# A change to a kernel

A Trainium2 kernel in raw Bass. Each change is traced through the code before it is run; then its result is given, and at the end why.

## The inputs

From the reference program:

~~~python
D_MODEL = 1024
BATCH = 1
SEQ = 2048
DEPTH = 1
CHUNK = 64
N_MIXERS = 4
EXPAND = 2
D_INNER = EXPAND * D_MODEL
EPS = 1e-6
CONV_K = 31
FOX_HEAD_DIM = 128
FOX_HEADS = D_INNER // FOX_HEAD_DIM
QUERY_BLOCK = 128
GLA_HEADS = 4
GLA_KEY_DIM = D_INNER // 2
GLA_DK = GLA_KEY_DIM // GLA_HEADS
GLA_DV = D_INNER // GLA_HEADS
GLA_GATE_RANK = 16
GLA_GATE_NORM = 16.0
LRU_CONV_K = 4
LRU_BLOCKS = 16
LRU_BLOCK_W = D_INNER // LRU_BLOCKS
LRU_C = 8.0
kernel_name = "hybrid_interleaved_conv_fox_gla_rglru"
_drawn_inputs = setup_inputs
def setup_inputs(seed: int = 0) -> dict:
    key = jax.random.key(seed)
    ks = iter(jax.random.split(key, 40))
    f32 = jnp.float32
    def nrm(shape, scale):
        return jax.random.normal(next(ks), shape, f32) * scale
    def gain(shape):
        return 1.0 + nrm(shape, 0.01)
    n0, n1, n2, n3 = _count(0), _count(1), _count(2), _count(3)
    E, D = D_INNER, D_MODEL
    a0 = jax.random.uniform(next(ks), (n3, E), f32, 0.9, 0.999)
    s = a0 ** (1.0 / LRU_C)
    lam = jnp.log(s) - jnp.log1p(-s)
    return {
        "x": nrm((BATCH, SEQ, D), 1.0),
        "norm_g": gain((DEPTH, D)),
        "final_g": gain((D,)),
        "conv_w_in": nrm((n0, D, 3 * E), D ** -0.5),
        "conv_w_dw": nrm((n0, CONV_K, E), CONV_K ** -0.5),
        "conv_b_dw": nrm((n0, E), 0.02),
        "conv_ln_g": gain((n0, E)),
        "conv_ln_b": nrm((n0, E), 0.02),
        "conv_w_out": nrm((n0, E, D), E ** -0.5),
        "fox_w_in": nrm((n1, D, 4 * E + FOX_HEADS), D ** -0.5),
        "fox_b_f": 2.0 + nrm((n1, FOX_HEADS), 0.5),
        "fox_w_out": nrm((n1, E, D), E ** -0.5),
        "gla_w_in": nrm((n2, D, 2 * GLA_KEY_DIM + 2 * E), D ** -0.5),
        "gla_w_g1": nrm((n2, D, GLA_GATE_RANK), D ** -0.5),
        "gla_w_g2": nrm((n2, GLA_GATE_RANK, GLA_KEY_DIM), GLA_GATE_RANK ** -0.5),
        "gla_b_g": nrm((n2, GLA_KEY_DIM), 0.02),
        "gla_gn_g": gain((n2, GLA_DV)),
        "gla_w_out": nrm((n2, E, D), E ** -0.5),
        "lru_w_in": nrm((n3, D, 2 * E), D ** -0.5),
        "lru_w_conv": nrm((n3, LRU_CONV_K, E), LRU_CONV_K ** -0.5),
        "lru_b_conv": nrm((n3, E), 0.02),
        "lru_w_a": nrm((n3, LRU_BLOCKS, LRU_BLOCK_W, LRU_BLOCK_W), LRU_BLOCK_W ** -0.5),
        "lru_b_a": nrm((n3, E), 0.02),
        "lru_w_x": nrm((n3, LRU_BLOCKS, LRU_BLOCK_W, LRU_BLOCK_W), LRU_BLOCK_W ** -0.5),
        "lru_b_x": nrm((n3, E), 0.02),
        "lru_lam": lam,
        "lru_w_out": nrm((n3, E, D), E ** -0.5),
    }
def setup_inputs(seed=0):
    import zlib
    import numpy as np
    out = dict(_drawn_inputs(seed))
    spreads = {}
    factors = {'norm_g': 24.663,
     'final_g': 200.0,
     'conv_b_dw': 46.43,
     'conv_ln_g': 200.0,
     'conv_ln_b': 129.333}
    for name, (base, spread) in spreads.items():
        noise = np.random.default_rng([zlib.crc32(name.encode()), seed]).standard_normal(out[name].shape)
        drawn = base * np.exp(spread * noise) if base else spread * noise
        out[name] = __import__('jax').numpy.asarray(drawn.astype(out[name].dtype))
    for name, factor in factors.items():
        out[name] = (out[name] * factor).astype(out[name].dtype)
    return out
~~~

## The kernel

This version passes the check below. Parts that the changes do not touch are left out, as marked.

~~~python
from contextlib import ExitStack
import concourse.bass as bass
from concourse import mybir
P = 128
SEQ = 2048
D = 1024
E = 2048
TAPS = 31
EPS = 1e-6
BLOCKS = E // P
KD = D // P
HALF = SEQ // 2
BANK = 512
TILES = SEQ // P
HALF_TILES = HALF // P
XG = 4
X_GROUPS = TILES // XG
GATELESS = (0, 1, 3, 5)
RAMP = 6
CHUNKS = 3 * BLOCKS
POOL_TAPS = 12
DVE_TAPS = TAPS - POOL_TAPS
POOL_ADDS = POOL_TAPS - 1
V_PAD = 32
V_LEN = V_PAD + SEQ
TAP0 = V_PAD - (TAPS - 1)
W_OUT_POOL = (2, 3, 12, 13, 14, 15)
W_OUT_DVE = tuple(kc for kc in range(BLOCKS) if kc not in W_OUT_POOL)
W_OUT_ACT = tuple(kc for kc in range(BLOCKS) if kc not in (2, 3))
PART_A, PART_B, PART_G = 0, 1, 2
class Chunk:
    def __init__(self, m, o):
        self.m, self.slot = m, o % 2
        self.number = 6 * m + o
        self.nth_in_slot = 3 * m + o // 2 + 1
# ... lines 36 to 49 left out
    def before(self):
        return Period(self.m, 0, self.low - 1) if self.par else Period(self.m - 1, 1, self.low - 1)
GATES_LEFT = len(GATELESS)
FIRST_LEFT = CHUNKS - GATES_LEFT
def left_group(blk, h):
    n = blk - (BLOCKS - GATES_LEFT)
    if blk < BLOCKS - 2:
        return 2 * (FIRST_LEFT + n) + h + 1
    return 2 * CHUNKS - 4 + 2 * h + (blk - (BLOCKS - 2)) + 1
LEFT_ORDER = [(blk, h) for blk in range(BLOCKS - GATES_LEFT, BLOCKS - 2) for h in range(2)]
LEFT_ORDER += [(blk, h) for h in range(2) for blk in (BLOCKS - 2, BLOCKS - 1)]
def chunk_order():
    order, gates = [], iter(range(BLOCKS))
    for c in range(BLOCKS):
        if c not in GATELESS:
            order.append((PART_G, next(gates)))
        order += [(PART_B, c), (PART_A, c)]
    return order + [(PART_G, blk) for blk in gates]
def conv_block_kernel(nc, x, ident_in, norm_g, final_g, w_in, w_dw, b_dw, ln_g, ln_b, w_out, out):
    f32, f32r = mybir.dt.float32, mybir.dt.float32r
    ALU, ACT = mybir.AluOpType, mybir.ActivationFunctionType
    ctx = ExitStack()
    with ctx:
        top = 16512
        def place(name, cols, dtype, at):
            return nc.alloc_sbuf_tensor_at(name, [P, cols], dtype, offset=at)
        H_BYTES = KD * SEQ * 4
        hT_hi = place("hT_hi", KD * SEQ, f32r, top)
        hT_lo = place("hT_lo", KD * SEQ, f32r, top + H_BYTES)
        R = top + 2 * H_BYTES
        KB = 1024
# ... lines 81 to 84 left out
        s_at = v_at + 2 * V_LEN * 4
        sig = place("sig", 2 * HALF, f32, s_at)
        pool_acc = place("pool_acc", 2 * HALF, f32, s_at + 8 * KB)
        prod = place("prod", 2 * HALF, f32, s_at + 16 * KB)
        conv_out = place("conv_out", 2 * HALF, f32, s_at + 24 * KB)
        gate_out = place("gate_out", HALF, f32, s_at + 32 * KB)
        c_at = s_at + 36 * KB
        x_ring = place("x_ring", 3 * XG * D, f32, v_at)
        sq_junk = place("sq_junk", D, f32, v_at + 48 * KB)
        wo_raw = place("wo_raw", BLOCKS * D, f32, top + H_BYTES)
        V = [place("V0", BLOCKS * P, f32, s_at), place("V1", BLOCKS * P, f32, R)]
        rows = place("rows", 2 * D, f32, v_at)
        tree = place("tree", BLOCKS * P, f32, v_at + 8 * KB)
        Y = [place("Y0", 2 * BLOCKS * P, f32r, s_at + 8 * KB), place("Y1", 2 * BLOCKS * P, f32r, R + 8 * KB)]
        G = place("G", BLOCKS * P, f32, s_at + 24 * KB)
# ... lines 100 to 113 left out
        mm = [ctx.enter_context(nc.psum_tensor(f"mm{h}", [P, HALF], f32)) for h in range(2)]
        acc = ctx.enter_context(nc.psum_tensor("acc", [P, SEQ], f32))
        mean_ps, rstd_ps, var_ps = acc[:, 0:P], acc[:, BANK:BANK + P], acc[:, 2 * BANK:2 * BANK + 1]
        v_spill = nc.dram_tensor("v_spill", [TILES, P, BLOCKS, P], f32, kind="Internal").ap()
        g_spill = nc.dram_tensor("g_spill", [TILES, P, BLOCKS, P], f32, kind="Internal").ap()
        def hT(t, half, k, lo, n):
            at = (half * KD + k) * HALF + lo
            return t[:, at:at + n]
        def v_cols(par, lo, n):
            return v_buf[:, par * V_LEN + lo:par * V_LEN + lo + n]
        def two(t, s, n):
            return t[:, s * n:(s + 1) * n]
        def wsp(slot, lo_part, k):
            at = (slot * 2 + lo_part) * KD * P + k * P
            return w_split[:, at:at + P]
        def sem(name):
            return ctx.enter_context(nc.semaphore(name))
# ... lines 131 to 135 left out
        w_in_sem = [sem(f"w_loaded{s}") for s in range(2)]
        w_hi, w_lo, mm_done = sem("w_hi"), sem("w_lo"), sem("mm_done")
        pads_zero, sig_ready, v_ready, gate_ready = sem("pads_zero"), sem("sig_ready"), sem("v_ready"), sem("gate_ready")
        taps_dve, taps_act = sem("taps_dve"), sem("taps_act")
        prod_ready, pool_added, tap_done, conv_ready = sem("prod_ready"), sem("pool_added"), sem("tap_done"), sem("conv_ready")
        gate_stored = sem("gate_stored")
        v_stored = [sem(f"v_stored{h}") for h in range(2)]
        V_in, rows_in = [sem(f"V_in{s}") for s in range(2)], [sem(f"rows_in{s}") for s in range(2)]
        G_in, fin_in, rows_stored = sem("G_in"), sem("fin_in"), [sem(f"rows_stored{s}") for s in range(2)]
# ... lines 145 to 147 left out
        first_slice, first_sum = sem("first_slice"), sem("first_sum")
        first_swished, first_gated, first_hi, first_lo = (sem("first_swished"), sem("first_gated"), sem("first_hi"),
                                                          sem("first_lo"))
        tree_step, mean_bc, centered, squared = sem("tree_step"), sem("mean_bc"), sem("centered"), sem("squared")
        var_col, var_eps, rstd_col, rstd_diag = sem("var_col"), sem("var_eps"), sem("rstd_col"), sem("rstd_diag")
        rstd_bc, scaled, swished, gate_silu = sem("rstd_bc"), sem("scaled"), sem("swished"), sem("gate_silu")
        gated, y_hi, y_lo, tile_done = sem("gated"), sem("y_hi"), sem("y_lo"), sem("tile_done")
        summed, row_sq, row_eps, row_rstd, row_out = sem("summed"), sem("row_sq"), sem("row_eps"), sem("row_rstd"), sem("row_out")
        TREE = 8
        block = ctx.enter_context(nc.Block())
        @block.sync
        def _(sp):
            def load_x(g):
                s = g % 3
                if g >= 3:
                    sp.wait_ge(transposed, KD * (g - 2))
                sp.dma_start(two(x_ring, s, XG * D).rearrange("p (i d) -> p i d", i=XG),
                             x[g * XG * P:(g + 1) * XG * P, :].rearrange("(i p) d -> p i d", p=P)).then_inc(x_in[s], 16)
            def load_w(ch, part, blk, guard=True):
                if guard:
                    sp.wait_ge(w_lo, ch.number - 1)
                sp.dma_start(two(w_raw, ch.slot, KD * P), w_in[part * BLOCKS + blk]).then_inc(w_in_sem[ch.slot], 16)
            def store_gate(blk, h, nth):
                sp.wait_ge(gate_ready, nth)
                sp.dma_start(g_spill[h * HALF_TILES:(h + 1) * HALF_TILES, :, blk, :].rearrange("i p t -> p i t"),
                             gate_out[:, :].rearrange("p (i t) -> p i t", t=P)).then_inc(gate_stored, 16)
            def store_v(blk, h):
                sp.wait_ge(conv_ready, 2 * blk + h + 1)
                sp.dma_start(v_spill[h * HALF_TILES:(h + 1) * HALF_TILES, :, blk, :].rearrange("i p t -> p i t"),
                             two(conv_out, h, HALF).rearrange("p (i t) -> p i t", t=P)).then_inc(v_stored[h], 16)
            def load_V(i, par):
                t = 2 * i + par
                sp.dma_start(V[par][:, :], v_spill[t].rearrange("p c t -> p (c t)")).then_inc(V_in[par], 16)
            def load_G(t):
                sp.dma_start(G[:, :], g_spill[t].rearrange("p c t -> p (c t)")).then_inc(G_in, 16)
            def load_w_out(h, pairs):
                sp.wait_ge(mm_done, 2 * CHUNKS - 2 + 2 * h)
                for n in pairs:
                    sp.dma_start(wo_raw[:, 2 * n * D:(2 * n + 2) * D].rearrange("p (k d) -> p k d", k=2),
                                 w_out[2 * n * P:(2 * n + 2) * P, :].rearrange("(k p) d -> p k d", p=P))\
                      .then_inc(wo_in[n], 16)
            def load_rows(t, par):
                sp.dma_start(two(rows, par, D), x[bass.ds(t * P, P), :]).then_inc(rows_in[par], 16)
            order = chunk_order()
            def period(p):
                first = 3 * p.par - p.lag
                for n in range(2 + p.has_gate):
                    part, blk = order[3 * p.low - p.lag + 3 + n]
                    load_w(Chunk(p.m, first + 3 + n), part, p.c + (blk - p.low))
                    if p.has_gate and n == 0:
                        for h in range(2):
                            store_gate(p.c - p.lag, h, 2 * (p.c - p.lag) + h + 1)
                if p.low:
                    store_v(p.c - 1, 0)
                    store_v(p.c - 1, 1)
# ... lines 203 to 217 left out
            for c in (BLOCKS - 2, BLOCKS - 1):
                period(Period(c // 2, c % 2, c))
            load_w(Chunk(0, CHUNKS - 1), *order[CHUNKS - 1])
            for n, (blk, h) in enumerate(LEFT_ORDER[:3]):
                store_gate(blk, h, 2 * (BLOCKS - GATES_LEFT) + n + 1)
            sp.wait_ge(v_ready, 2 * BLOCKS)
            sp.wait_ge(v_stored[0], 16 * (BLOCKS - 1))
            sp.dma_start(V[0][:, 0:(BLOCKS - 1) * P].rearrange("p (c t) -> p c t", t=P),
                         v_spill[0, :, 0:BLOCKS - 1, :]).then_inc(V_in[0], 16)
# ... lines 227 to 229 left out
            store_v(BLOCKS - 1, 1)
            sp.wait_ge(w_lo, CHUNKS)
            for h in range(2):
                sp.wait_ge(v_stored[h], 16 * BLOCKS)
            load_V(0, 1)
            store_gate(*LEFT_ORDER[5], 2 * (BLOCKS - GATES_LEFT) + 6)
# ... lines 236 to 241 left out
            load_w_out(1, range(BLOCKS // 4, BLOCKS // 4 + 1))
            sp.wait_ge(gated, 1)
            load_G(1)
            load_w_out(1, range(BLOCKS // 4 + 1, BLOCKS // 2))
            store_gate(*LEFT_ORDER[7], 2 * (BLOCKS - GATES_LEFT) + 8)
            sp.wait_ge(y_lo, 1)
            load_V(1, 0)
            for t in range(2):
# ... lines 250 to 252 left out
            def slot(i, par, low):
                t = 2 * i + par
                if low + 1 < TILES:
                    sp.wait_ge(gated, t + 1)
                    load_G(t + 1)
                if low + 2 < TILES:
                    sp.wait_ge(y_lo, t + 1)
                    load_V(i + 1, par)
                if low >= 1:
                    sp.wait_ge(row_out, t)
                    sp.dma_start(out[bass.ds((t - 1) * P, P), :], two(rows, 1 - par, D)).then_inc(rows_stored[1 - par], 16)
                    if low + 1 < TILES:
                        sp.wait_ge(rows_stored[1 - par], 16 * (i + par))
                        load_rows(t + 1, 1 - par)
# ... lines 267 to 275 left out
        def _(act):
            def square_x(g):
                act.wait_ge(x_in[g % 3], 16 * (g // 3 + 1))
                for i in range(0, XG, 2):
                    n = g * XG + i
                    if n:
                        act.wait_ge(x_squared, n // 2)
                    nc.scalar.activation(sq_junk[:, :], x_ring[:, ((g % 3) * XG + i) * D:((g % 3) * XG + i + 1) * D],
                                         ACT.Square, accum_out=ss[:, n:n + 1]).then_inc(x_squared, 1)
            def h_high(g):
                for k in range(KD):
                    act.wait_ge(transposed, g * KD + k + 1)
                    nc.scalar.activation(hT(hT_hi, g // 2, k, (g % 2) * BANK, BANK), acc[:, (k % 4) * BANK:(k % 4 + 1) * BANK],
                                         ACT.Copy, scale=nrm[:, k:k + 1]).then_inc(h_hi, 1)
            def split_hi(ch, guard):
                act.wait_ge(w_in_sem[ch.slot], 16 * ch.nth_in_slot)
                if guard:
                    act.wait_ge(mm_done, 2 * ch.number - 2)
                nc.scalar.activation(w_split[:, ch.slot * 2 * KD * P:(ch.slot * 2 + 1) * KD * P],
                                     two(w_raw, ch.slot, KD * P), ACT.Copy).then_inc(w_hi, 1)
            def sigmoid_b(p, h):
                if p.low:
                    act.wait_ge(mm_done, 2 * p.b.number + h + 1)
                    act.wait_ge(v_ready, 2 * p.c + h - 1)
                else:
                    act.wait_ge(mm_done, 2 * h + 1)
                nc.scalar.activation(two(sig, h, HALF), mm[h][:, :], ACT.Sigmoid).then_inc(sig_ready, 1)
            def gate_copy(groups, h, nth):
                act.wait_ge(mm_done, groups)
                if not isinstance(nth, int) or nth > 0:
                    act.wait_ge(gate_stored, 16 * nth)
                nc.scalar.activation(gate_out[:, :], mm[h][:, :], ACT.Copy).then_inc(gate_ready, 1)
            def stage_taps(blk, par):
                nc.scalar.activation(w_cur_act[:, par * 16:par * 16 + POOL_TAPS],
                                     wdw[:, bass.ds(blk * TAPS, POOL_TAPS)], ACT.Copy).then_inc(taps_act, 1)
                nc.scalar.activation(w_cur_act[:, par * 16 + 15:par * 16 + 16], bdw[:, bass.ds(blk, 1)],
                                     ACT.Copy).then_inc(taps_act, 1)
            def products(blk, par, low, h, taps):
                for k in taps:
                    n = 2 * POOL_ADDS * blk + POOL_ADDS * h + k - 1
                    if k == 0:
                        act.wait_ge(v_ready, 2 * blk + h + 1)
                        act.wait_ge(taps_act, 2 * blk + 2)
                        if low >= 1:
                            act.wait_ge(conv_ready, 2 * blk + h - 1)
                        dst = two(pool_acc, h, HALF)
                    else:
                        if low or h or k > 2:
                            act.wait_ge(pool_added, n - 1)
                        dst = two(prod, (POOL_ADDS * h + k - 1) % 2, HALF)
                    w = w_cur_act[:, par * 16 + k:par * 16 + k + 1]
                    src = v_cols(par, TAP0 + k + h * HALF, HALF)
                    if k == 0:
                        nc.scalar.activation(dst, src, ACT.Identity, scale=w,
# ... lines 330 to 342 left out
                    products(*done, 0, range(9, POOL_TAPS))
                    products(*done, 1, range(0, 3))
                    sigmoid_b(p, 0)
                    products(*done, 1, range(3, 7))
                    sigmoid_b(p, 1)
                    split_hi(p.split_next[1], True)
                    products(*done, 1, range(7, POOL_TAPS))
                else:
                    products(*done, 0, range(3, 5))
                    sigmoid_b(p, 0)
                    products(*done, 0, range(5, 9))
                    sigmoid_b(p, 1)
                    split_hi(p.split_next[0], True)
                    products(*done, 0, range(9, POOL_TAPS))
                    products(*done, 1, range(0, POOL_TAPS))
                stage_taps(p.c, p.par)
                products(p.c, p.par, p.low, 0, range(0, 3))
            square_x(0)
            act.wait_ge(consts_in[5], 16)
            square_x(1)
            h_high(0)
            split_hi(Chunk(0, 0), False)
            split_hi(Chunk(0, 1), False)
            square_x(2)
            h_high(1)
            square_x(3)
            h_high(2)
            h_high(3)
            act.wait_ge(consts_in[1], 16)
            act.wait_ge(consts_in[2], 16)
            p0 = Period(0, 0, 0)
            sigmoid_b(p0, 0)
            sigmoid_b(p0, 1)
            act.wait_ge(mm_done, 3)
            split_hi(Chunk(0, 2), False)
            stage_taps(0, 0)
            products(0, 0, 0, 0, range(0, 3))
            for c in range(1, RAMP):
                period(Period(c // 2, c % 2, c))
            with act.Fori(RAMP // 2, BLOCKS // 2) as m:
                period(Period(m, 0, RAMP))
                period(Period(m, 1, RAMP + 1))
            last = (BLOCKS - 1, 1, BLOCKS - 1)
            def left_gate(n):
                blk, h = LEFT_ORDER[n]
                gate_copy(left_group(blk, h), h, 2 * (BLOCKS - GATES_LEFT) + n)
            split_hi(Chunk(0, FIRST_LEFT + 1), True)
            products(*last, 0, range(3, 9))
            left_gate(0)
            products(*last, 0, range(9, POOL_TAPS))
            products(*last, 1, range(0, 2))
            left_gate(1)
            split_hi(Chunk(0, FIRST_LEFT + 2), True)
            products(*last, 1, range(2, 7))
            left_gate(2)
            products(*last, 1, range(7, 11))
            left_gate(3)
            split_hi(Chunk(0, FIRST_LEFT + 3), True)
            products(*last, 1, range(11, POOL_TAPS))
            left_gate(4)
            left_gate(5)
            def w_out_hi(kcs):
                for kc in kcs:
                    act.wait_ge(wo_in[kc // 2], 16)
                    nc.scalar.activation(hT_hi[:, kc * D:(kc + 1) * D], wo_raw[:, kc * D:(kc + 1) * D], ACT.Copy)\
                      .then_inc(wo_hi, 1)
            def silu_gate(t):
                act.wait_ge(G_in, 16 * (t + 1))
                nc.scalar.activation(G[:, :], G[:, :], ACT.Silu).then_inc(gate_silu, 1)
            def swish(t, s, blocks=range(BLOCKS), done=swished):
                act.wait_ge(scaled, t + 1)
                for k in blocks:
                    tile = V[s][:, k * P:(k + 1) * P]
                    last = nc.scalar.activation(tile, tile, ACT.Silu, scale=lng[:, k:k + 1], bias=lnb[:, k:k + 1])
                last.then_inc(done, 1)
            def square_v(t, s, low):
                act.wait_ge(centered, t + 1)
                if low >= 1:
                    act.wait_ge(var_col, t)
                nc.scalar.activation(tree[:, :], V[s][:, :], ACT.Square).then_inc(squared, 1)
            def split_y(t, s, low):
                act.wait_ge(gated, t + 1)
                if low >= 2:
                    act.wait_ge(tile_done, t - 1)
                else:
                    act.wait_ge(v_stored[1], 16 * BLOCKS)
                    act.wait_ge(mm_done, 2 * CHUNKS)
                nc.scalar.activation(Y[s][:, 0:BLOCKS * P], V[s][:, :], ACT.Copy).then_inc(y_hi, 1)
            def slot(i, par, low):
                t = 2 * i + par
                if low >= 1:
                    act.wait_ge(summed, t)
                    if low >= 3:
                        act.wait_ge(row_eps, t - 2)
                    nc.scalar.activation(mm[1 - par][:, :], two(rows, 1 - par, D), ACT.Square,
                                         accum_out=rss[:, 1 - par:2 - par]).then_inc(row_sq, 1)
                if low < TILES - 1:
                    silu_gate(t + 1)
                    swish(t + 1, 1 - par)
                if low + 2 < TILES:
                    square_v(t + 2, par, low + 2)
                if low < TILES - 1:
                    split_y(t + 1, 1 - par, low + 1)
            act.wait_ge(consts_in[3], 16)
            act.wait_ge(consts_in[4], 16)
            square_v(0, 0, 0)
            w_out_hi(W_OUT_ACT[:2])
            left_gate(6)
            silu_gate(0)
            swish(0, 0, range(0, BLOCKS // 2), first_swished)
            swish(0, 0, range(BLOCKS // 2, BLOCKS), swished)
            act.wait_ge(first_gated, 1)
            act.wait_ge(v_stored[1], 16 * BLOCKS)
            act.wait_ge(mm_done, 2 * CHUNKS)
            nc.scalar.activation(Y[0][:, 0:HALF], V[0][:, 0:HALF], ACT.Copy).then_inc(first_hi, 1)
            act.wait_ge(gated, 1)
            nc.scalar.activation(Y[0][:, HALF:2 * HALF], V[0][:, HALF:2 * HALF], ACT.Copy).then_inc(y_hi, 1)
            square_v(1, 1, 1)
            w_out_hi(W_OUT_ACT[2:6])
            left_gate(7)
            w_out_hi(W_OUT_ACT[6:])
            slot(0, 0, 0)
            slot(0, 1, 1)
            slot(1, 0, 2)
            slot(1, 1, 3)
            with act.Fori(2, TILES // 2 - 1) as i:
                slot(i, 0, 4)
                slot(i, 1, 5)
            for t in range(TILES - 2, TILES + 1):
                slot(t // 2, t % 2, t)
        @block.vector
        def _(dve):
            nc.vector.memset(half4, -0.5).then_inc(half_set, 1)
            def square_x(g):
                dve.wait_ge(x_in[g % 3], 16 * (g // 3 + 1))
                for i in range(1, XG, 2):
                    n = g * XG + i
                    tile = x_ring[:, ((g % 3) * XG + i) * D:((g % 3) * XG + i + 1) * D]
                    if n > 1:
                        dve.wait_ge(x_squared_dve, n // 2)
                    nc.vector.scalar_tensor_tensor(out=mm[1][:, :], in0=tile, scalar=1.0, in1=tile, op0=ALU.mult,
                                                   op1=ALU.mult, accum_out=ss[:, n:n + 1]).then_inc(x_squared_dve, 1)
            def mean_square(g):
                dve.wait_ge(x_squared, XG // 2 * (g + 1))
                dve.wait_ge(x_squared_dve, XG // 2 * (g + 1))
                if g:
                    dve.wait_ge(x_rstd, g)
                nc.vector.tensor_scalar(ms4, ss[:, g * XG:(g + 1) * XG], 1.0 / D, EPS, op0=ALU.mult, op1=ALU.add)\
                  .then_inc(x_ms, 1)
            def h_low(g):
                for k in range(KD):
                    dve.wait_ge(h_hi, g * KD + k + 1)
                    at = (g // 2, k, (g % 2) * BANK, BANK)
                    nc.vector.scalar_tensor_tensor(out=hT(hT_lo, *at), in0=acc[:, (k % 4) * BANK:(k % 4 + 1) * BANK],
                                                   scalar=nrm[:, k:k + 1], in1=hT(hT_hi, *at).bitcast(f32),
                                                   op0=ALU.mult, op1=ALU.subtract).then_inc(h_lo, 1)
            def split_lo(ch):
                dve.wait_ge(w_hi, ch.number + 1)
                n = KD * P
                at = ch.slot * 2 * n
                nc.vector.tensor_tensor(w_split[:, at + n:at + 2 * n], two(w_raw, ch.slot, n),
                                        w_split[:, at:at + n].bitcast(f32), ALU.subtract).then_inc(w_lo, 1)
            def glu(p, h):
                if p.low:
                    dve.wait_ge(mm_done, 2 * p.a.number + h + 1)
                else:
                    dve.wait_ge(mm_done, 2 * h + 2)
                dve.wait_ge(sig_ready, 2 * p.c + h + 1)
                if p.low >= 2:
                    dve.wait_ge(conv_ready, 2 * p.c - 2)
                nc.vector.tensor_tensor(v_cols(p.par, V_PAD + h * HALF, HALF), mm[h][:, :], two(sig, h, HALF),
                                        ALU.mult).then_inc(v_ready, 1)
            def stage_taps(blk, par, low):
                if low:
                    dve.wait_ge(conv_ready, 2 * blk)
                nc.vector.tensor_copy(w_cur[:, par * 32:par * 32 + DVE_TAPS],
                                      wdw[:, bass.ds(blk * TAPS + POOL_TAPS, DVE_TAPS)]).then_inc(taps_dve, 1)
            def conv_taps(blk, par, low, ks):
                for k in ks:
                    src = v_cols(par, TAP0 + POOL_TAPS + k, SEQ)
                    w = w_cur[:, par * 32 + k:par * 32 + k + 1]
                    if k == 0:
                        dve.wait_ge(v_ready, 2 * blk + 2)
                        dve.wait_ge(taps_dve, blk + 1)
                        if low:
                            dve.wait_ge(conv_ready, 2 * blk)
                        nc.vector.tensor_scalar(acc[:, :], src, w, None, op0=ALU.mult).then_inc(tap_done, 1)
                    else:
                        dve.wait_ge(tap_done, DVE_TAPS * blk + k)
                        nc.vector.scalar_tensor_tensor(out=acc[:, :], in0=src, scalar=w, in1=acc[:, :],
                                                       op0=ALU.mult, op1=ALU.add).then_inc(tap_done, 1)
            def merge(blk, low, h):
                dve.wait_ge(tap_done, DVE_TAPS * (blk + 1))
                dve.wait_ge(pool_added, 2 * POOL_ADDS * blk + POOL_ADDS * (h + 1))
                if low:
                    dve.wait_ge(v_stored[h], 16 * blk)
                nc.vector.tensor_tensor(two(conv_out, h, HALF), acc[:, h * HALF:(h + 1) * HALF], two(pool_acc, h, HALF),
                                        ALU.add).then_inc(conv_ready, 1)
            def period(p):
                before = p.before()
                done = (before.c, before.par, before.low)
                if before.late_v:
                    glu(before, 1)
# ... lines 546 to 601 left out
            merge(BLOCKS - 1, BLOCKS - 1, 1)
            dve.wait_ge(taps_dve, BLOCKS)
            dve.wait_ge(taps_act, 2 * BLOCKS)
            nc.vector.memset(ones_e[:, :], 1.0 / E).then_inc(ones_set, 1)
            def w_out_lo(kcs):
                for kc in kcs:
                    dve.wait_ge(wo_hi, W_OUT_ACT.index(kc) + 1)
                    nc.vector.tensor_tensor(hT_lo[:, kc * D:(kc + 1) * D], wo_raw[:, kc * D:(kc + 1) * D],
                                            hT_hi[:, kc * D:(kc + 1) * D].bitcast(f32), ALU.subtract).then_inc(wo_lo, 1)
            def blocks_of(t):
                return t.rearrange("p (c t) -> p c t", t=P)
            def center(t, s):
                dve.wait_ge(mean_bc, t + 1)
                nc.vector.tensor_tensor(blocks_of(V[s][:, :]), blocks_of(V[s][:, :]),
                                        mean_ps.unsqueeze(1).broadcast_to([P, BLOCKS, P]), ALU.subtract)\
                  .then_inc(centered, 1)
            def variance_eps(t, s, low):
                dve.wait_ge(var_col, t + 1)
                if low >= 2:
                    dve.wait_ge(rstd_col, t - 1)
                nc.vector.tensor_scalar(veps[:, s:s + 1], var_ps, EPS, None, op0=ALU.add).then_inc(var_eps, 1)
            def diagonal(t, s, low):
                dve.wait_ge(rstd_col, t + 1)
                if low >= 1:
                    dve.wait_ge(rstd_bc, t)
                nc.vector.tensor_scalar(diag[:, :], ident[:, :], rcol[:, s:s + 1], float(E),
                                        op0=ALU.mult, op1=ALU.mult).then_inc(rstd_diag, 1)
            def scale_v(t, s):
                dve.wait_ge(rstd_bc, t + 1)
                nc.vector.tensor_tensor(blocks_of(V[s][:, :]), blocks_of(V[s][:, :]),
                                        rstd_ps.unsqueeze(1).broadcast_to([P, BLOCKS, P]), ALU.mult).then_inc(scaled, 1)
            def gate_v(t, s):
                dve.wait_ge(swished, t + 1)
                dve.wait_ge(gate_silu, t + 1)
                nc.vector.tensor_tensor(V[s][:, :], V[s][:, :], G[:, :], ALU.mult).then_inc(gated, 1)
            def split_y(t, s):
                dve.wait_ge(y_hi, t + 1)
                n = BLOCKS * P
                nc.vector.tensor_tensor(Y[s][:, n:2 * n], V[s][:, :], Y[s][:, 0:n].bitcast(f32),
                                        ALU.subtract).then_inc(y_lo, 1)
            def slot(i, par, low):
                t = 2 * i + par
                other = 1 - par
                rows_t = two(rows, other, D)
                if low >= 1:
                    dve.wait_ge(tile_done, t)
                    dve.wait_ge(rows_in[other], 16 * (i + par))
                    nc.vector.tensor_tensor(rows_t, mm[other][:, :], rows_t, ALU.add).then_inc(summed, 1)
                if low < TILES - 1:
                    variance_eps(t + 1, other, low + 1)
                if low < TILES - 1:
                    diagonal(t + 1, other, low + 1)
                if low >= 1:
                    dve.wait_ge(row_sq, t)
                    if low >= 3:
                        dve.wait_ge(row_rstd, t - 2)
                    nc.vector.tensor_scalar(reps[:, other:other + 1], rss[:, other:other + 1], 1.0 / D, EPS,
                                            op0=ALU.mult, op1=ALU.add).then_inc(row_eps, 1)
                if low >= 1:
                    dve.wait_ge(row_rstd, t)
                    if low == 1:
                        dve.wait_ge(fin_in, 16)
                    nc.vector.scalar_tensor_tensor(out=rows_t, in0=rows_t, scalar=rrs[:, other:other + 1], in1=fin_g[:, :],
                                                   op0=ALU.mult, op1=ALU.mult).then_inc(row_out, 1)
                if low < TILES - 1:
                    scale_v(t + 1, other)
                if low + 2 < TILES:
                    center(t + 2, par)
                if low < TILES - 1:
                    gate_v(t + 1, other)
                    split_y(t + 1, other)
            dve.wait_ge(V_in[0], 16)
            dve.wait_ge(conv_ready, 2 * BLOCKS)
            nc.vector.tensor_copy(V[0][:, (BLOCKS - 1) * P:BLOCKS * P], conv_out[:, 0:P]).then_inc(first_slice, 1)
            for n, (src, ready, nth) in enumerate(((V[0], first_slice, 1), (tree, squared, 1))):
                dve.wait_ge(ready, nth)
                nc.vector.tensor_reduce(tree_sum[:, :], src[:, :].rearrange("p (c t) -> p t c", t=P),
                                        axis=mybir.AxisListType.X, op=ALU.add).then_inc(first_sum, 1)
                if n == 0:
                    center(0, 0)
            variance_eps(0, 0, 0)
            diagonal(0, 0, 0)
            scale_v(0, 0)
            w_out_lo(W_OUT_DVE[:2])
            center(1, 1)
            for lo, swish_done, gate_done in ((0, first_swished, first_gated), (HALF, swished, gated)):
                dve.wait_ge(swish_done, 1)
                if lo == 0:
                    dve.wait_ge(gate_silu, 1)
                nc.vector.tensor_tensor(V[0][:, lo:lo + HALF], V[0][:, lo:lo + HALF], G[:, lo:lo + HALF], ALU.mult)\
                  .then_inc(gate_done, 1)
            n = BLOCKS * P
            for lo, hi_done, lo_done in ((0, first_hi, first_lo), (HALF, y_hi, y_lo)):
                dve.wait_ge(hi_done, 1)
                nc.vector.tensor_tensor(Y[0][:, n + lo:n + lo + HALF], V[0][:, lo:lo + HALF],
                                        Y[0][:, lo:lo + HALF].bitcast(f32), ALU.subtract).then_inc(lo_done, 1)
            w_out_lo(W_OUT_DVE[2:4])
            variance_eps(1, 1, 1)
            w_out_lo(W_OUT_DVE[4:5])
            diagonal(1, 1, 1)
            w_out_lo(W_OUT_DVE[5:7])
            scale_v(1, 1)
            w_out_lo(W_OUT_DVE[7:])
            center(2, 0)
            gate_v(1, 1)
            split_y(1, 1)
            slot(0, 1, 1)
            slot(1, 0, 2)
            slot(1, 1, 3)
            with dve.Fori(2, TILES // 2 - 1) as i:
                slot(i, 0, 4)
                slot(i, 1, 5)
            for t in range(TILES - 2, TILES + 1):
                slot(t // 2, t % 2, t)
        @block.gpsimd
        def _(pool):
            pool.wait_ge(half_set, 1)
            for g in range(X_GROUPS):
                pool.wait_ge(x_ms, g + 1)
                if g:
                    pool.wait_ge(x_scaled, XG * g)
                nc.gpsimd.tensor_tensor(rs4, ms4, half4, ALU.pow).then_inc(x_rstd, 1)
                pool.wait_ge(x_rstd, g + 1)
                for i in range(XG):
                    tile = x_ring[:, ((g % 3) * XG + i) * D:((g % 3) * XG + i + 1) * D]
                    nc.gpsimd.tensor_scalar(tile, tile, rs4[:, i:i + 1], 1.0, op0=ALU.mult, op1=ALU.mult)\
                      .then_inc(x_scaled, 1)
            def sum_products(blk, low):
                for h in range(2):
                    for k in range(1, POOL_TAPS):
                        n = 2 * POOL_ADDS * blk + POOL_ADDS * h + k - 1
                        pool.wait_ge(prod_ready, 2 * POOL_TAPS * blk + POOL_TAPS * h + k + 1)
                        if low or h or k > 1:
                            pool.wait_ge(pool_added, n)
                        sums = two(pool_acc, h, HALF)
                        nc.gpsimd.tensor_tensor(sums, sums, two(prod, (POOL_ADDS * h + k - 1) % 2, HALF), ALU.add)\
                          .then_inc(pool_added, 1)
            sum_products(0, 0)
            with pool.Fori(1, BLOCKS) as blk:
                sum_products(blk, 1)
            def add_blocks(src, steps):
                n = BLOCKS * P
                for s in range(4):
                    n //= 2
                    a = src if s == 0 else tree
                    if s:
                        pool.wait_ge(tree_step, steps + s)
                    nc.gpsimd.tensor_tensor(tree[:, 0:n], a[:, 0:n], a[:, n:2 * n], ALU.add).then_inc(tree_step, 1)
            def rstd(t, s, low):
                pool.wait_ge(var_eps, t + 1)
                if low >= 2:
                    pool.wait_ge(rstd_diag, t - 1)
                nc.gpsimd.tensor_tensor(rcol[:, s:s + 1], veps[:, s:s + 1], half4[:, 0:1], ALU.pow).then_inc(rstd_col, 1)
            def mean_tree(i, s):
                t = 2 * i + s
                pool.wait_ge(V_in[s], 16 * (i + 1))
                pool.wait_ge(var_col, t)
                add_blocks(V[s], TREE * (t - 1))
            def var_tree(t):
                pool.wait_ge(squared, t + 1)
                add_blocks(tree, TREE * (t - 1) + 4)
            def slot(i, par, low):
                t = 2 * i + par
                other = 1 - par
                if low < TILES - 1:
                    rstd(t + 1, other, low + 1)
                if low >= 1:
                    pool.wait_ge(row_eps, t)
                    if low >= 3:
                        pool.wait_ge(row_out, t - 2)
                    nc.gpsimd.tensor_tensor(rrs[:, other:other + 1], reps[:, other:other + 1], half4[:, 0:1], ALU.pow)\
                      .then_inc(row_rstd, 1)
                if low == 0:
                    w_out_lo(W_OUT_POOL[2:])
                if low + 2 < TILES:
                    mean_tree(i + 1, par)
                    var_tree(t + 2)
            def w_out_lo(kcs):
                for kc in kcs:
                    if kc not in W_OUT_ACT:
                        pool.wait_ge(wo_in[kc // 2], 16)
                        nc.gpsimd.tensor_copy(hT_hi[:, kc * D:(kc + 1) * D], wo_raw[:, kc * D:(kc + 1) * D])\
                          .then_inc(wo_hi_pool, 1)
                        pool.wait_ge(wo_hi_pool, W_OUT_POOL.index(kc) + 1)
                    else:
                        pool.wait_ge(wo_hi, W_OUT_ACT.index(kc) + 1)
                    nc.gpsimd.tensor_tensor(hT_lo[:, kc * D:(kc + 1) * D], wo_raw[:, kc * D:(kc + 1) * D],
                                            hT_hi[:, kc * D:(kc + 1) * D].bitcast(f32), ALU.subtract)\
                      .then_inc(wo_lo_pool, 1)
            rstd(0, 0, 0)
            mean_tree(0, 1)
            w_out_lo(W_OUT_POOL[:2])
            var_tree(1)
            slot(0, 0, 0)
            slot(0, 1, 1)
            slot(1, 0, 2)
            slot(1, 1, 3)
            with pool.Fori(2, TILES // 2 - 1) as i:
                slot(i, 0, 4)
                slot(i, 1, 5)
            for t in range(TILES - 2, TILES + 1):
                slot(t // 2, t % 2, t)
        @block.tensor
        def _(pe):
            pe.wait_ge(consts_in[0], 16)
            def transpose_x(g):
                pe.wait_ge(x_scaled, XG * (g + 1))
                for k in range(KD):
                    n = g * KD + k
                    if n >= 4:
                        pe.wait_ge(h_lo, n - 3)
                    for i in range(XG):
                        col = ((g % 3) * XG + i) * D + k * P
                        last = nc.tensor.transpose(acc[:, (k % 4) * BANK + i * P:(k % 4) * BANK + (i + 1) * P],
                                                   x_ring[:, col:col + P], ident[:, :])
                    last.then_inc(transposed, 1)
            def project(ch, h, between=None):
                pe.wait_ge(w_lo, ch.number + 1)
                for k in range(KD):
                    for wp, hp in ((0, hT_hi), (0, hT_lo), (1, hT_hi)):
                        for b in range(2):
                            last = nc.tensor.matmul(mm[h][:, b * BANK:(b + 1) * BANK], wsp(ch.slot, wp, k),
                                                    hT(hp, h, k, b * BANK, BANK),
                                                    start=(k == 0 and wp == 0 and hp is hT_hi),
                                                    stop=(k == KD - 1 and wp == 1))
                    if between and k in between:
                        between[k]()
                last.then_inc(mm_done, 1)
            def period(p):
                if p.has_gate:
                    for h in range(2):
                        pe.wait_ge(v_ready, 2 * p.c + h - 1)
                        project(p.gate, h)
                for h in range(2):
                    if p.has_gate:
                        pe.wait_ge(gate_ready, 2 * (p.c - p.lag) + h + 1)
                    else:
                        pe.wait_ge(v_ready, 2 * p.c + h - 1)
                    project(p.b, h)
                for h in range(2):
                    pe.wait_ge(sig_ready, 2 * p.c + h + 1)
                    project(p.a, h)
            transpose_x(0)
            transpose_x(1)
            pe.wait_ge(h_lo, 2 * KD)
            project(Chunk(0, 0), 0)
            transpose_x(2)
            transpose_x(3)
            pe.wait_ge(sig_ready, 1)
            project(Chunk(0, 1), 0)
            pe.wait_ge(h_lo, 4 * KD)
            project(Chunk(0, 0), 1)
            pe.wait_ge(sig_ready, 2)
            project(Chunk(0, 1), 1)
            for c in range(1, RAMP):
                period(Period(c // 2, c % 2, c))
            with pe.Fori(RAMP // 2, BLOCKS // 2) as m:
                period(Period(m, 0, RAMP))
                period(Period(m, 1, RAMP + 1))
            def mean_matmul(t, low):
                if low == 0:
                    pe.wait_ge(ones_set, 1)
                    pe.wait_ge(first_sum, 1)
                    sums = tree_sum
                else:
                    pe.wait_ge(tree_step, TREE * (t - 1) + 4)
                    pe.wait_ge(centered, t)
                    sums = tree
                nc.tensor.matmul(mean_ps, ones_e[:, :], sums[:, 0:P], start=True, stop=True).then_inc(mean_bc, 1)
            def var_matmul(t, low):
                if low == 0:
                    pe.wait_ge(first_sum, 2)
                    sums = tree_sum
                else:
                    pe.wait_ge(tree_step, TREE * t)
                    pe.wait_ge(var_eps, t)
                    sums = tree
                nc.tensor.matmul(var_ps, sums[:, 0:P], ones_e[:, 0:1], start=True, stop=True).then_inc(var_col, 1)
            def rstd_matmul(t, low):
                pe.wait_ge(rstd_diag, t + 1)
                if low >= 1:
                    pe.wait_ge(scaled, t)
                nc.tensor.matmul(rstd_ps, ones_e[:, :], diag[:, :], start=True, stop=True).then_inc(rstd_bc, 1)
# ... lines 885 to 894 left out
            def slot(i, par, low):
                t = 2 * i + par
                if low == 0:
                    pe.wait_ge(first_lo, 1)
                else:
                    pe.wait_ge(y_lo, t + 1)
                if low >= 2:
                    pe.wait_ge(row_sq, t - 1)
                n = BLOCKS * P
                var_after, rstd_after, mean_after = (2, 5, 11) if low == 0 else (0, 2, 7)
                for k in range(BLOCKS):
                    if low == 0 and k in W_OUT_DVE:
                        pe.wait_ge(wo_lo, W_OUT_DVE.index(k) + 1)
                    elif low == 0:
                        pe.wait_ge(wo_lo_pool, W_OUT_POOL.index(k) + 1)
                    if low == 0 and k == BLOCKS // 2:
                        pe.wait_ge(y_lo, 1)
                    for yp, wo in ((0, hT_hi), (0, hT_lo), (1, hT_hi)):
                        for b in range(2):
                            last = nc.tensor.matmul(mm[par][:, b * BANK:(b + 1) * BANK],
                                                    Y[par][:, yp * n + k * P:yp * n + (k + 1) * P],
                                                    wo[:, k * D + b * BANK:k * D + (b + 1) * BANK],
                                                    start=(k == 0 and yp == 0 and wo is hT_hi),
                                                    stop=(k == BLOCKS - 1 and yp == 1))
                    if k == var_after and low + 1 < TILES:
                        var_matmul(t + 1, low + 1)
                    if k == rstd_after and low + 1 < TILES:
                        rstd_matmul(t + 1, low + 1)
                    if k == mean_after and low + 2 < TILES:
                        mean_matmul(t + 2, low + 2)
                last.then_inc(tile_done, 1)
# ... lines 926 to 934 left out
def kernel(**inputs):
# ... lines 936 to 939 left out
    def arr(name):
        return np.asarray(inputs[name])
    def by_partition(a):
        return np.ascontiguousarray(a.reshape(-1, P).T)
    x = arr("x")
    arrays = {
# ... lines 946 to 949 left out
        "w_in": np.ascontiguousarray(
            arr("conv_w_in")[0].reshape(KD, P, CHUNKS, P).transpose(2, 1, 0, 3).reshape(CHUNKS, P, KD * P)),
        "w_dw": np.ascontiguousarray(
            arr("conv_w_dw")[0].reshape(TAPS, BLOCKS, P).transpose(2, 1, 0).reshape(P, BLOCKS * TAPS)),
# ... lines 954 to 959 left out
    args = [nc.dram_tensor(f"{n}_dram", a.shape, mb.dt.from_np(a.dtype), kind="ExternalInput").ap()
            for n, a in arrays.items()]
    out = nc.dram_tensor("out_dram", (SEQ, D), mb.dt.float32, kind="ExternalOutput").ap()
# ... lines 963 to 966 left out
~~~

## The check

Each version is built for the chip and then run in the instruction-level simulator with its race detector on. The run must end, and the outputs must be finite and agree with the reference within bounds. A version can fail by a data race, a semaphore race, a deadlock, NaN or inf, wrong values, a read of memory that it has not written, or a refusal by the build. The simulator fills memory that was never written with NaN and refuses most reads of bytes that still belong to an earlier tile.

## Change 1, to the kernel above

~~~diff
--- before.py
+++ after.py
@@ -425,7 +425,6 @@
                 if low >= 2:
                     act.wait_ge(tile_done, t - 1)
                 else:
-                    act.wait_ge(v_stored[1], 16 * BLOCKS)
                     act.wait_ge(mm_done, 2 * CHUNKS)
                 nc.scalar.activation(Y[s][:, 0:BLOCKS * P], V[s][:, :], ACT.Copy).then_inc(y_hi, 1)
             def slot(i, par, low):
@@ -450,14 +449,13 @@
             left_gate(6)
             silu_gate(0)
             swish(0, 0, range(0, BLOCKS // 2), first_swished)
-            swish(0, 0, range(BLOCKS // 2, BLOCKS), swished)
+            square_v(1, 1, 1)
             act.wait_ge(first_gated, 1)
             act.wait_ge(v_stored[1], 16 * BLOCKS)
-            act.wait_ge(mm_done, 2 * CHUNKS)
             nc.scalar.activation(Y[0][:, 0:HALF], V[0][:, 0:HALF], ACT.Copy).then_inc(first_hi, 1)
+            swish(0, 0, range(BLOCKS // 2, BLOCKS), swished)
             act.wait_ge(gated, 1)
             nc.scalar.activation(Y[0][:, HALF:2 * HALF], V[0][:, HALF:2 * HALF], ACT.Copy).then_inc(y_hi, 1)
-            square_v(1, 1, 1)
             w_out_hi(W_OUT_ACT[2:6])
             left_gate(7)
             w_out_hi(W_OUT_ACT[6:])
@@ -684,14 +682,14 @@
             scale_v(0, 0)
             w_out_lo(W_OUT_DVE[:2])
             center(1, 1)
-            for lo, swish_done, gate_done in ((0, first_swished, first_gated), (HALF, swished, gated)):
+            n = BLOCKS * P
+            for lo, swish_done, gate_done, hi_done, lo_done in ((0, first_swished, first_gated, first_hi, first_lo),
+                                                                (HALF, swished, gated, y_hi, y_lo)):
                 dve.wait_ge(swish_done, 1)
                 if lo == 0:
                     dve.wait_ge(gate_silu, 1)
                 nc.vector.tensor_tensor(V[0][:, lo:lo + HALF], V[0][:, lo:lo + HALF], G[:, lo:lo + HALF], ALU.mult)\
                   .then_inc(gate_done, 1)
-            n = BLOCKS * P
-            for lo, hi_done, lo_done in ((0, first_hi, first_lo), (HALF, y_hi, y_lo)):
                 dve.wait_ge(hi_done, 1)
                 nc.vector.tensor_tensor(Y[0][:, n + lo:n + lo + HALF], V[0][:, lo:lo + HALF],
                                         Y[0][:, lo:lo + HALF].bitcast(f32), ALU.subtract).then_inc(lo_done, 1)
@@ -702,8 +700,8 @@
             w_out_lo(W_OUT_DVE[5:7])
             scale_v(1, 1)
             w_out_lo(W_OUT_DVE[7:])
+            gate_v(1, 1)
             center(2, 0)
-            gate_v(1, 1)
             split_y(1, 1)
             slot(0, 1, 1)
             slot(1, 0, 2)
@@ -780,7 +778,8 @@
                 for kc in kcs:
                     if kc not in W_OUT_ACT:
                         pool.wait_ge(wo_in[kc // 2], 16)
-                        nc.gpsimd.tensor_copy(hT_hi[:, kc * D:(kc + 1) * D], wo_raw[:, kc * D:(kc + 1) * D])\
+                        nc.gpsimd.tensor_scalar(hT_hi[:, kc * D:(kc + 1) * D], wo_raw[:, kc * D:(kc + 1) * D], 1.0, 1.0,
+                                                op0=ALU.mult, op1=ALU.mult)\
                           .then_inc(wo_hi_pool, 1)
                         pool.wait_ge(wo_hi_pool, W_OUT_POOL.index(kc) + 1)
                     else:
~~~

### Trace

1. Hunks, in order.
   - ACT `split_y`, low < 2: loses `v_stored[1]`, keeps `mm_done`. Touches Y[1].
   - ACT tile 0: `square_v(1, 1, 1)` moves ahead of `first_gated`. The second-half swish moves behind the `first_hi` copy. `mm_done >= 96` goes.
   - DVE: the gate and low-split loops become one.
   - DVE: `gate_v(1, 1)` now precedes `center(2, 0)`.
   - Pool: `tensor_copy` into hT_hi becomes `tensor_scalar` times 1.0 twice.

2. Does Y[0] need `mm_done >= 96`? Y0 is 2·2048·4 = 16 KB at s_at+8K, so s_at+8K..24K: pool_acc and prod. No operand of the matmuls that `mm_done` counts is printed there. Their last readers are Pool's adds and DVE's `merge`. DVE passes `dve.wait_ge(conv_ready, 2 * BLOCKS)` before `center(0, 0)`, and `merge` itself waited for `pool_added`. ACT passed `centered >= 1` in `square_v(0, 0, 0)`. The copy is ordered after all of them.

3. Y[1] is at R+8K, whose earlier tenants are in left-out lines. `split_y(1, 1, 1)`, run in `slot(0, 0, 0)`, still has `act.wait_ge(mm_done, 2 * CHUNKS)`. The same ACT stream also passed `v_stored[1] >= 256` before `first_hi`, so the removed wait was a repeat.

4. Did the dropped wait shield other ACT work? `w_out_hi(W_OUT_ACT[2:6])` writes hT_hi for kc 4..7, columns 4096..8191, all half 0. It waits `wo_in`, whose loads follow mm_done >= 94 for h=0. LEFT_ORDER's tail is (14,0),(15,0),(14,1),(15,1), so only half-1 groups 95 and 96 remain. For kc >= 8, `load_w_out(1, ...)` waits 96. `left_gate(7)` has left_group(15,1) = 92+2+1+1 = 96, its own wait. mm[1] is therefore read only after its group is complete.

5. Can early `square_v(1)` deadlock? It needs centered 2 and var_col 1. DVE reaches `center(1, 1)` after `w_out_lo(W_OUT_DVE[:2])`, kc 0 and 1, needing wo_hi 2, which ACT issued earlier. `center(1, 1)` needs mean_bc 2, hence tree_step 4 from Pool's `mean_tree(0, 1)`, which needs V_in[1] 16 and var_col 1. SP's `load_V(0, 1)` stands before its `gated` wait. The PE calls for tile 1's mean are left out; in the old order DVE likewise had to pass `center(1, 1)` before any gating, so that call cannot depend on `first_gated`. No new cycle.

6. Is tree free then? Square 1 overwrites tree (v_at+8K..16K). centered 2 implies mean_bc 2, so the mean matmul has read tree after all four Pool steps. DVE's tile-0 reduction of tree feeds first_sum 2, then var_col 1. Pool's `var_tree(1)` waits squared 2. Both sides are ordered.

7. Fused loop. DVE gates half 0 (first_gated 1), then waits first_hi 1. ACT meets first_gated, v_stored[1], copies, and issues the second swish with no further wait beyond scaled 1. DVE subtracts (first_lo 1), waits swished 1, gates (gated 1), waits y_hi 1; ACT copies after gated 1; y_lo becomes 1. It advances at every turn. The subtract's read of gated V[0] goes through first_gated to first_hi, so the same-engine read-after-write the Trainium skill's VectorE page warns about has a semaphore path. `n` is defined before its use. Columns 0..1023 and 1024..2047 are disjoint between the swish and the first subtract.

8. V[0] reload: SP waits y_lo 1, raised by the second subtract. The first subtract is earlier in VectorE's strict FIFO, and DVE's own waits cover both ACT copies. G(1) loads after gated 1, the later of the two G readers in that FIFO.

9. PE tile 0 starts on first_lo 1. At k=2 the variance matmul needs tree_step 8 and var_eps 1; k=4 and 5 need wo_lo 3 and 4, made before `variance_eps(1, 1, 1)`. rstd at k=5 needs kc 2, 3 from Pool, issued before `var_tree(1)`; diagonal 1 follows wo_lo 5. It proceeds.

10. `gate_v(1, 1)` needs swished 2 and gate_silu 2. ACT `slot(0, 0, 0)` issues `silu_gate(1)` and `swish(1, 1)` before `square_v(2, 0, 2)`, needing G_in 32 and scaled 2; both are available. `center(2, 0)` needs mean_bc 3: PE k=11 with wo_lo 10, tree_step 12, centered 2, and V_in[0] 32, which followed y_lo 1. ACT then takes centered 3, then gated 2, then y_hi 2. The swap touches V[1] against V[0], and each count keeps its meaning.

11. Pool `tensor_scalar` has immediates, SBUF in and f32r out; the f32 form already runs on Pool. Times 1.0 is exact, so the value rounds only on output, and the low part subtracts whatever hi was stored. `wo_hi_pool` still increments once, followed by its wait.

12. Riskiest new access: the earlier Y[0] write over pool_acc, closed by the conv_ready wait ahead of `centered`. No fault follows from the printed lines; a pass is the forecast.

Verdict before the run: it passes the check (chance of passing: 91 in 100).

### Result

The version passed the check.

## Why change 1 passed

A near version deadlocked:

~~~text
DeadlockException: Deadlock detected!
simulate(): machine quiescent with 23 timeline(s) still parked — deadlock:
  core 0 I-1479: parked on SemWait { wait: SyncWait { sync_type: semaphore, id: 165, ant_name: Some("centered"), wait_mode: sem_ge_imm, wait_value: Some(3), wait_reg: None }, receive_overhead_ns: 4 }
  core 0 I-2530: parked on SemWait { wait: SyncWait { sync_type: semaphore, id: 176, ant_name: Some("y_hi"), wait_mode: sem_ge_imm, wait_value: Some(2), wait_reg: None }, receive_overhead_ns: 7 }
[cut]
~~~

From that version to this one:

~~~diff
--- before.py
+++ after.py
@@ -702,6 +702,6 @@
             w_out_lo(W_OUT_DVE[7:])
             gate_v(1, 1)
+            center(2, 0)
             split_y(1, 1)
-            center(2, 0)
             slot(0, 1, 1)
             slot(1, 0, 2)
~~~

The riskiest place is the tile-1 handoff between DVE and ACT. In ACT's `slot(0, 0, 0)`, `square_v(2, 0, 2)` stands before `split_y(1, 1, 1)`, and its first wait is `act.wait_ge(centered, t + 1)`, so centered 3. Only after it can ACT raise `y_hi` to 2.

On DVE, `split_y(1, 1)` waits `y_hi` 2, and `center(2, 0)` is what raises `centered` to 3. The line that keeps this right is `center(2, 0)` standing before `split_y(1, 1)`. Moving `gate_v(1, 1)` ahead of it is harmless, because its `swished` 2 and `gate_silu` 2 come from ACT before the `centered` wait.

The near version issues `split_y(1, 1)` first. Its message shows I-1479 parked on `centered` 3 and I-2530 on `y_hi` 2. These are likely ACT's square and DVE's split, each behind the other; the message names no engines.

The rule comes from the code: each engine runs its waits in stream order, so an increment placed behind a wait cannot feed that wait.

On a chip. No chip run of this version is shown, and a pass in the simulator leaves that open.

The trace in hindsight. The forecast was right. Step 10 decided it: it followed "ACT then takes centered 3, then gated 2, then y_hi 2" and placed `center(2, 0)` before the split that needs `y_hi` 2. The recounted waits (tree_step 12, wo_lo 10, V_in[0] 32, centered 3) agree with the code. Step 12 ranked the earlier Y[0] write as riskiest, while the near version's run shows that the order traced in step 10 is the fragile one. Step 5 leaned partly on left-out PE calls for tile 1's mean, arguing from the old order. The pass settles for the simulator the doubts about the early square, the fused loop and Pool's `tensor_scalar`.

To carry over. When a change reorders calls on one engine near a two-way handoff, list the waits of the partner engine in its stream order, and check that every increment it awaits before its own signal is issued ahead of the wait on that signal.
